# A change to a kernel

A Trainium2 kernel in raw Bass. Each change is traced through the code before it is run; then its result is given, and at the end why.

## The inputs

From the reference program:

~~~python
D_MODEL = 1024
BATCH = 1
SEQ = 2048
DEPTH = 2
CHUNK = 64
HEAD_DIM = 64
RMS_EPS = 1e-6
ATTN_SCALE = HEAD_DIM ** -0.5
A_HEADS = 4
A_V_DIM = 2 * HEAD_DIM
A_QK = A_HEADS * 2 * HEAD_DIM
A_WIDTH = A_HEADS * A_V_DIM
A_Q_BLOCK = 128
B_HEADS = 8
B_KV_HEADS = 2
B_GROUP = B_HEADS // B_KV_HEADS
B_WIDTH = B_HEADS * HEAD_DIM
B_KV = B_KV_HEADS * HEAD_DIM
WINDOW = 128
WINDOW_CHUNKS = WINDOW // CHUNK
T5_BUCKETS = 32
T5_MAX_DIST = 128
C_HEADS = 16
C_WIDTH = C_HEADS * HEAD_DIM
C_LEFT_CHUNKS = 8
C_BAND = (C_LEFT_CHUNKS + 1) * CHUNK
C_REL_CLIP = 128
EVEN_SIZES = (A_QK, A_QK, A_WIDTH, A_WIDTH, B_WIDTH, B_KV, B_KV, B_WIDTH)
EVEN_IN = 2 * A_QK + 2 * A_WIDTH + 2 * B_WIDTH + 2 * B_KV
EVEN_OUT = A_WIDTH + B_WIDTH
ODD_IN = 4 * C_WIDTH
N_EVEN = (DEPTH + 1) // 2
N_ODD = DEPTH // 2
kernel_name = 'chunk_causal_hybrid_diffattn_swa_chunkattn'
_drawn_inputs = setup_inputs
def setup_inputs(seed: int = 0) -> dict:
    key = jax.random.key(seed)
    ks = jax.random.split(key, 12)
    def nrm(k, shape, scale):
        return jax.random.normal(k, shape, jnp.float32) * scale
    return {
        'x': nrm(ks[0], (BATCH, SEQ, D_MODEL), 1.0),
        'norm_g': 1.0 + nrm(ks[1], (DEPTH, D_MODEL), 0.02),
        'final_g': 1.0 + nrm(ks[2], (D_MODEL,), 0.02),
        't5_table': nrm(ks[3], (T5_BUCKETS, A_HEADS + B_HEADS), 0.2),
        'w_in_even': nrm(ks[4], (N_EVEN, D_MODEL, EVEN_IN), D_MODEL ** -0.5),
        'w_out_even': nrm(ks[5], (N_EVEN, EVEN_OUT, D_MODEL), EVEN_OUT ** -0.5),
        'lam_params': nrm(ks[6], (N_EVEN, 4, HEAD_DIM), 0.1),
        'subln_g': 1.0 + nrm(ks[7], (N_EVEN, A_V_DIM), 0.02),
        'sinks': nrm(ks[8], (N_EVEN, B_HEADS), 0.5),
        'w_in_odd': nrm(ks[9], (N_ODD, D_MODEL, ODD_IN), D_MODEL ** -0.5),
        'w_out_odd': nrm(ks[10], (N_ODD, C_WIDTH, D_MODEL), C_WIDTH ** -0.5),
        'c_rel_bias': nrm(ks[11], (N_ODD, C_HEADS, 2 * C_REL_CLIP + 1), 0.2),
    }
def setup_inputs(seed=0):
    import zlib
    import numpy as np
    out = dict(_drawn_inputs(seed))
    spreads = {}
    factors = {'norm_g': 4.019, 'final_g': 7.758, 'subln_g': 8.0, 'sinks': 64.0, 'c_rel_bias': 7.612}
    for name, (base, spread) in spreads.items():
        noise = np.random.default_rng([zlib.crc32(name.encode()), seed]).standard_normal(out[name].shape)
        drawn = base * np.exp(spread * noise) if base else spread * noise
        out[name] = jnp.asarray(drawn.astype(out[name].dtype))
    for name, factor in factors.items():
        out[name] = (out[name] * factor).astype(out[name].dtype)
    return out
~~~

## The kernel

This version passes the check below. Parts that the changes do not touch are left out, as marked.

~~~python
from contextlib import ExitStack
import concourse.bass as bass
from concourse import mybir
F32 = mybir.dt.float32
F32R = mybir.dt.float32r
ALU = mybir.AluOpType
ACT = mybir.ActivationFunctionType
AX = mybir.AxisListType
P = 128
SEQ, D = 2048, 1024
KC = D // P
TILES = SEQ // P
BLK = 512
NBLK = SEQ // BLK
TPB = BLK // P
HD = 64
# ... lines 17 to 25 left out
REL = 383
ROW = 384
SLAB = 256
# ... lines 29 to 51 left out
class Stage:
    def __init__(self, nc, ctx, name, before=None):
        self.nc, self.ctx, self.name, self.before = nc, ctx, name, before
# ... lines 55 to 58 left out
    def sb(self, name, shape, dt=F32):
        return self.ctx.enter_context(self.nc.sbuf_tensor(f"{self.name}_{name}", shape, dt))
    def ps(self, name, shape):
        return self.ctx.enter_context(self.nc.psum_tensor(f"{self.name}_{name}", shape, F32))
# ... lines 63 to 67 left out
def project(nc, before, name, keep, x_dram, g_dram, w_dram, w_loaded, blocks, slabs, scr, held, ahead, src=None, ready=None):
    with ExitStack() as ctx:
        st = Stage(nc, ctx, name, before)
        norm = g_dram is not None
        HK, HT = KC // 2, BLK
        PASSES = SEQ // (2 * HT)
        A11, S2, S1, A12, S3, A22, S4 = range(7)
        own = 14 - len(held)
        own_sb = st.sb("operands", [P, own, HK * HT], F32R)
        places = [place.rearrange("p (c t) -> p c t", c=HK) for place in held + [own_sb[:, i, :] for i in range(own)]]
        a_hi, a_lo = places[0:7], places[7:14]
        w_hi = st.sb("w_hi", [P, 7, HK, P], F32R)
        w_lo = st.sb("w_lo", [P, 7, HK, P], F32R)
        raws = [st.sb("w_raw0", [P, KC * SLAB]) if ready is None else ready.w, st.sb("w_raw1", [P, KC * SLAB])]
        raw = [r[:, :].rearrange("p (c n) -> p c n", c=KC) for r in raws]
        t2 = st.sb("t2", [P, HK, P])
        f_all = st.sb("f", [P, 4, HK * P])
        hi_out = st.sb("hi_out", [P, 2, HT], F32R)
        lo_out = st.sb("lo_out", [P, 2, HT], F32R)
        full_out = st.sb("full_out", [P, 2, HT])
        first_sum, near_sum, far_sum = (st.sb(x, [P, HT]) for x in ("first_sum", "near_sum", "far_sum"))
        XS = 4
        x_sb = st.sb("x", [P, XS if ready is None else 2, D])
        x_buf = [x_sb[:, i, :] for i in range(XS)] if ready is None else [ready.x[:, 0, :], ready.x[:, 1, :], x_sb[:, 0, :], x_sb[:, 1, :]]
# ... lines 92 to 99 stand in the diff
            st.sem(x) for x in ("sq_done", "mean_done", "root_done", "inv_done", "xn_done", "xn_stored"))
        x_turned, cast, split, dve_sums, pool_sums = (st.sem(x) for x in ("x_turned", "cast", "split", "dve_sums", "pool_sums"))
        lent_loaded = st.sem("lent_loaded")
        half_loaded = {o: st.sem(f"half_loaded{o}") for o in ("a11", "a12", "a21", "a22")}
        w_cast, w_made, w_lent = st.sem("w_cast"), st.sem("w_made"), st.sem("w_lent")
        mm_done, copied, taken, act_done, dve_done, v_turned = (
            st.sem(x) for x in ("mm_done", "copied", "taken", "act_done", "dve_done", "v_turned"))
        stored_a, stored_b = st.sems("stored_a", 2), st.sems("stored_b", 2)
        if norm:
            tables, at = x_sb[:, 0:2, :].rearrange("p a b -> p (a b)"), 0
            lam_sb, prod = tables[:, 0:4 * HD].rearrange("p (a d) -> p a d", a=4), tables[:, 4 * HD:6 * HD].rearrange("p (a d) -> p a d", a=2)
            at = 6 * HD
# ... lines 112 to 124 left out
        N = len(slabs)
        G = PASSES * N
        PAIRS = TPB
        PREP = TILES // PASSES if norm else 0
        QUADS = ((0, 0), (1, 1), (1, 0), (0, 1))
        def tile_of(b):
            q, side = divmod(b, 2)
            p, q = divmod(q, PAIRS)
            return p * 2 * TPB + q + (0 if side else TPB)
        LENT = (4, 5)
        HEAD = (A11, S1, A12, S2, S3, A22, S4)
        LAST, NEXT = N - 1, N
        PS, DS = (4, 0) if norm else (3, PAIRS)
        def slot_of(b):
            return b % 2 if b in (6, 7) else b % XS
        def tile_at(b):
            if b in LENT:
                return raws[1][:, (b - LENT[0]) * D:(b - LENT[0] + 1) * D]
            return x_buf[slot_of(b)]
        arrivals = [[b for b in range(2 * PAIRS) if b not in LENT and slot_of(b) == i] + [("prep", j) for j in range(PREP) if j % XS == i]
                    + [2 * PAIRS + i] for i in range(XS)]
        def arrived(eng, b):
# ... lines 147 to 151 left out
        def halves_of(q):
            b = 2 * q if q < 3 * PAIRS // 2 else 2 * (q - 2)
            second, first = tile_at(b), tile_at(b + 1)
            a22 = g_sb[:, q % 2 * HK * P:(q % 2 + 1) * HK * P] if q >= 3 * PAIRS // 2 else second[:, HK * P:D]
            return first[:, 0:HK * P], first[:, HK * P:D], second[:, 0:HK * P], a22
        def operand_of(q, o):
            a11, a12, a21, a22 = halves_of(q)
            return {A11: a11, S2: f_all[:, 2 * (q % 2) + 1, :], S1: f_all[:, 2 * (q % 2), :], A12: a12, S3: a21, A22: a22, S4: a12}[o]
        STEPS = [(0, o) for o in range(6)] + [(1, A11), (0, S4)] + [(1, o) for o in range(1, 7)]
        def turn_at(q, o):
            if q < PAIRS:
# ... lines 163 to 179 stand in the diff
            return slice(q, q + TPB + 1, TPB)
        def block_of(n):
            e, quad = divmod(n, 4)
            p, s = divmod(e, N)
            rows, cols = QUADS[quad]
            return blocks[2 * slabs[s] + cols], p * 2 * HT + rows * HT
        kinds = [block_of(n)[0][0] for n in range(4 * G)]
        seconds = [sum(k != "v" for k in kinds[:n]) for n in range(4 * G + 1)]
        vs = [n for n in range(4 * G) if kinds[n] == "v"]
        v_index = {n: i for i, n in enumerate(vs)}
        V = len(vs) // PASSES
# ... lines 191 to 197 left out
        def quarters(e):
            r = raw[e % 2]
            return r[:, 0:HK, 0:P], r[:, 0:HK, P:SLAB], r[:, HK:KC, 0:P], r[:, HK:KC, P:SLAB]
# ... lines 201 to 205 left out
        def _(pool):
            st.clear_before(pool)
            def load_weights(e):
                first = slabs[e % N] * SLAB
                pool.dma_start(raw[e % 2], w_v[:, :, first:first + SLAB]).then_inc(w_loaded[e % 2], 16)
            def low(e, k):
                pool.wait_ge(w_cast, 7 * e + k + 1)
                nc.gpsimd.tensor_tensor(w_lo[:, k, :, :], w_source(e, k), w_hi[:, k, :, :].bitcast(F32), ALU.subtract).then_inc(w_made, 1)
            def first_weights(e):
# ... lines 215 to 218 left out
                nc.gpsimd.tensor_tensor(b11, b12, b11, ALU.subtract).then_inc(w_made, 1)
                pool.wait_ge(w_made, made_before(e) + 2)
                nc.gpsimd.tensor_tensor(t2[:, :, :], b22, b11, ALU.subtract).then_inc(w_made, 1)
# ... lines 222 to 224 left out
            def third_weights(e):
                b11, b12, b21, b22 = quarters(e)
                low(e, 3)
                nc.gpsimd.tensor_tensor(b12, b22, b12, ALU.subtract).then_inc(w_made, 1)
                low(e, 4)
            def last_weights(e):
                b11, b12, b21, b22 = quarters(e)
                pool.wait_ge(w_made, made_before(e) + 6)
                nc.gpsimd.tensor_tensor(b21, b21, t2[:, :, :], ALU.subtract).then_inc(w_made, 1)
# ... lines 234 to 238 left out
            def sums_of(q):
                a11, a12, a21, a22 = halves_of(q)
                if norm:
                    pool.wait_ge(xn_done, 2 * q + 1)
                    if q >= 2:
                        pool.wait_ge(x_turned, 7 * (q - 1))
                    nc.gpsimd.tensor_tensor(operand_of(q, S1), a21, a22, ALU.add).then_inc(pool_sums, 1)
                    pool.wait_ge(xn_done, 2 * q + 2)
                    pool.wait_ge(pool_sums, PS * q + 1)
                else:
                    pool.wait_ge(dve_sums, q + 1)
                    arrived(pool, 2 * q + 1)
                    if q >= 2:
                        pool.wait_ge(x_turned, 7 * (q - 1))
                nc.gpsimd.tensor_tensor(operand_of(q, S2), operand_of(q, S1), a11, ALU.subtract).then_inc(pool_sums, 1)
                nc.gpsimd.tensor_tensor(a21, a11, a21, ALU.subtract).then_inc(pool_sums, 1)
                pool.wait_ge(x_turned, turn_at(q, A12) + 1)
                pool.wait_ge(pool_sums, PS * q + PS - 2)
                nc.gpsimd.tensor_tensor(a12, a12, operand_of(q, S2), ALU.subtract).then_inc(pool_sums, 1)
            if norm:
                nc.gpsimd.memset(keep["ident"][:, :], 0.0).then_inc(ident_set, 1)
# ... lines 260 to 264 left out
            for q in range(PAIRS):
                sums_of(q)
                if q == LENT[0] // 2:
                    pool.wait_ge(x_turned, 7 * (q + 1))
# ... lines 269 to 275 left out
            def weight_sums(e):
# ... lines 277 to 279 left out
                nc.gpsimd.tensor_tensor(b11, b12, b11, ALU.subtract).then_inc(w_made, 1)
                pool.wait_ge(w_made, made_before(e) + 1)
                nc.gpsimd.tensor_tensor(t2[:, :, :], b22, b11, ALU.subtract).then_inc(w_made, 1)
                nc.gpsimd.tensor_tensor(b12, b22, b12, ALU.subtract).then_inc(w_made, 1)
                pool.wait_ge(w_lent, 4)
                pool.wait_ge(w_made, made_before(e) + 2)
                nc.gpsimd.tensor_tensor(b21, b21, t2[:, :, :], ALU.subtract).then_inc(w_made, 1)
# ... lines 287 to 295 left out
        def _(sp):
            def load_tile(b):
                if b in (6, 7):
                    sp.wait_ge(x_turned, 7)
                if b >= 2 * PAIRS:
                    sp.wait_ge(x_turned, 7 * PAIRS)
# ... lines 302 to 305 left out
            def load_halves(place, o):
                for q in (PAIRS + 2, PAIRS + 3):
# ... lines 308 to 312 left out
                    else:
                        sp.wait_ge(x_turned, turn_at(q - 2, o) + 1)
                        sp.wait_ge(dve_sums, DS + 6)
                    sp.dma_start(half, xn_v[tile_of(2 * q + (place in ("a11", "a12")))][:, at:at + HK * P]).then_inc(half_loaded[place], 16)
            def load_prep(i):
                sp.wait_ge(x_turned, 7 * PAIRS)
# ... lines 319 to 326 left out
            def load_tables():
                sp.wait_ge(x_turned, 7 * PAIRS * PASSES)
# ... lines 329 to 334 left out
                sp.dma_start(keep["sink"][:, :], src["sinks"].partition_broadcast(P)[:, 0]).then_inc(tables_loaded, 16)
# ... lines 336 to 339 left out
            def spread_row(r):
# ... lines 341 to 343 left out
                rows = bass.AP(tensor=one.tensor, offset=one.offset, ap=[[REL, heads], [0, P], [1, REL]])
                sp.dma_start(scr[("skew_a", "skew_b", "skew_c")[r]][:, :, 0:REL], rows).then_inc(rows_spread, 16)
            def store(n):
                (kind, factor, dest, at), first = block_of(n)
                buf, halves = n % 2, (stored_a[n % 2], stored_b[n % 2])
                if kind == "qk":
                    sp.wait_ge(act_done, n + 1)
                    sp.dma_start(qh[at:at + P, first:first + HT], hi_out[:, buf, :].bitcast(F32)).then_inc(stored_a[buf], 16)
                    sp.wait_ge(dve_done, seconds[n + 1])
                    sp.dma_start(ql[at:at + P, first:first + HT], lo_out[:, buf, :].bitcast(F32)).then_inc(stored_b[buf], 16)
                elif kind == "gate":
                    sp.wait_ge(dve_done, seconds[n + 1])
                    for part, sem in enumerate(halves):
                        lo = part * HT // 2
                        sp.dma_start(gt[at:at + P, first + lo:first + lo + HT // 2], hi_out[:, buf, lo:lo + HT // 2].bitcast(F32)).then_inc(sem, 16)
                else:
                    sp.wait_ge(act_done, n + 1)
                    values = hi_out[:, buf, :].bitcast(F32).rearrange("p (t c) -> p t c", c=P)
                    for part, sem in enumerate(halves):
# ... lines 363 to 366 left out
                        else:
                            sp.dma_start(scr[dest][at // HD + part][:, first // P:first // P + TPB, :],
                                         values[:, :, part * HD:(part + 1) * HD]).then_inc(sem, 16)
# ... lines 370 to 374 left out
            for e in range(G):
# ... lines 376 to 381 left out
                if p == 0 and s == N - 3:
                    for b in range(2 * PAIRS, 2 * PAIRS + XS):
                        load_tile(b)
                    load_halves("a22", A22)
                for n in range(4 * e, 4 * e + 4):
                    if e == LAST and n % 4 in (0, 1, 3):
                        load_halves(*{0: ("a11", A11), 1: ("a21", S3), 3: ("a12", S4)}[n % 4])
# ... lines 389 to 406 left out
        def _(act):
# ... lines 408 to 411 left out
            early_junk = full_out[:, :, :].rearrange("p a b -> p (a b)")
            late_junk = f_all[:, 2:4, :].rearrange("p a n -> p (a n)")
            def square_first(q):
                square(2 * q, tile_of(2 * q), early_junk)
            def square_second(q):
                square(2 * q + 1, tile_of(2 * q + 1), hi_out[:, :, :].bitcast(F32).rearrange("p a b -> p (a b)"))
            def root_pair(q):
                act.wait_ge(mean_done, q + 1)
                nc.scalar.activation(root[:, pair_cols(q)], mean[:, pair_cols(q)], ACT.Sqrt).then_inc(root_done, 1)
# ... lines 421 to 428 stand in the diff
            def high_late(o):
                high(PAIRS + 2, o)
                high(PAIRS + 3, o)
            def cast_weights(e, k):
                if e >= G:
                    return
                act.wait_ge(w_loaded[e % 2], 16 * (e // 2 + 1))
# ... lines 436 to 438 left out
                    act.wait_ge(mm_done, 7 * (e - 1) + k + 1)
                nc.scalar.activation(w_hi[:, k, :, :], w_source(e, k), ACT.Copy).then_inc(w_cast, 1)
            def leave(n):
                (kind, factor, dest, at), first = block_of(n)
                buf = n % 2
                if n >= 2:
                    act.wait_ge(stored_a[buf], 16 * (n // 2))
# ... lines 446 to 452 stand in the diff
                    nc.scalar.activation(hi_out[:, buf, :], full_out[:, buf, :], ACT.Copy, scale=factor).then_inc(act_done, 1)
                else:
                    nc.scalar.activation(lo_out[:, buf, :].bitcast(F32), full_out[:, buf, :], ACT.Sigmoid).then_inc(act_done, 1)
            if norm:
                square_first(0)
                square_second(0)
                root_pair(0)
# ... lines 460 to 462 left out
            for q in range(PAIRS):
                high(q, HEAD[0])
                high(q, HEAD[1])
                high(q, HEAD[2])
                high(q, HEAD[3])
                if norm and q + 2 < PAIRS:
                    square_first(q + 2)
                high(q, HEAD[4])
                if norm and q + 2 < PAIRS:
                    square_second(q + 2)
                high(q, HEAD[5])
                high(q, HEAD[6])
# ... lines 475 to 482 left out
            for e in range(G):
                p, s = divmod(e, N)
                last, following = e == LAST, e == NEXT
                turns = [kinds[4 * e + i] == "v" for i in range(4)]
                act.wait_ge(mm_done, 7 * e + 1)
                if e >= 1:
                    act.wait_ge(taken, 6 * (e - 1) + 3)
                nc.scalar.activation(first_sum[:, :], acc[4 * e % 6][:, :], ACT.Copy).then_inc(copied, 1)
# ... lines 491 to 494 left out
                if last:
                    high_early(A11)
                cast_weights(e + 1, 0)
                if following:
                    high_late(S1)
# ... lines 500 to 532 left out
                if following:
                    high_late(S4)
# ... lines 535 to 540 left out
                if last:
                    high_early(S4)
# ... lines 543 to 546 left out
                if last:
                    high_late(S2)
                if p == 0 and norm and 1 <= s <= PREP:
                    t = 2 * TPB + s - 1
                    if s == 1:
                        act.wait_ge(x_turned, 7 * PAIRS)
# ... lines 553 to 557 left out
        def _(dve):
# ... lines 559 to 571 left out
                dve.wait_ge(sq_done, 2 * q + 2)
                mean_of(pair_cols(q))
            def invert_pair(q):
                dve.wait_ge(root_done, q + 1)
                invert(pair_cols(q))
            def scale_one(b):
                if b == 0:
# ... lines 579 to 586 stand in the diff
            def low_late(o):
                low(PAIRS + 2, o)
                low(PAIRS + 3, o)
            def first_sum_of(q):
                a11, a12, a21, a22 = halves_of(q)
                arrived(dve, 2 * q)
                if q >= 2:
                    dve.wait_ge(x_turned, turn_at(q - 2, S1) + 1)
                    dve.wait_ge(pool_sums, 3 * (q - 2) + 1)
                nc.vector.tensor_tensor(operand_of(q, S1), a21, a22, ALU.add).then_inc(dve_sums, 1)
            def early_first_sums():
                dve.wait_ge(x_turned, 7 * PAIRS)
                if norm:
                    dve.wait_ge(sq_done, 2 * PAIRS + PREP)
                for side in range(2):
                    q = PAIRS + side
# ... lines 603 to 605 left out
                    nc.vector.tensor_tensor(operand_of(q, S1), a21, a22, ALU.add).then_inc(dve_sums, 1)
            def early_second_sums():
                for side in range(2):
                    q = PAIRS + side
                    a11, a12, a21, a22 = halves_of(q)
                    dve.wait_ge(dve_sums, DS + 1 + side)
                    nc.vector.tensor_tensor(operand_of(q, S2), operand_of(q, S1), a11, ALU.subtract).then_inc(dve_sums, 1)
            def early_third_sums():
                for side in range(2):
                    a11, a12, a21, a22 = halves_of(PAIRS + side)
                    nc.vector.tensor_tensor(a21, a11, a21, ALU.subtract).then_inc(dve_sums, 1)
            def early_fourth_sums():
                for side in range(2):
                    q = PAIRS + side
                    a11, a12, a21, a22 = halves_of(q)
                    dve.wait_ge(x_turned, turn_at(q, A12) + 1)
                    dve.wait_ge(dve_sums, DS + 3 + side)
                    nc.vector.tensor_tensor(a12, a12, operand_of(q, S2), ALU.subtract).then_inc(dve_sums, 1)
            def late_sums():
                for side in range(2):
                    q = PAIRS + 2 + side
# ... lines 627 to 629 left out
                    dve.wait_ge(x_turned, turn_at(q - 2, S1) + 1)
                    dve.wait_ge(dve_sums, DS + 3 + side)
                    nc.vector.tensor_tensor(operand_of(q, S1), a21, a22, ALU.add).then_inc(dve_sums, 1)
                for side in range(2):
# ... lines 634 to 636 left out
                    dve.wait_ge(x_turned, turn_at(q - 2, S2) + 1)
                    dve.wait_ge(dve_sums, DS + 9 + side)
                    nc.vector.tensor_tensor(operand_of(q, S2), operand_of(q, S1), a11, ALU.subtract).then_inc(dve_sums, 1)
            def late_third_sums():
                for side in range(2):
                    a11, a12, a21, a22 = halves_of(PAIRS + 2 + side)
                    nc.vector.tensor_tensor(a21, a11, a21, ALU.subtract).then_inc(dve_sums, 1)
            def late_fourth_sums():
                for side in range(2):
                    q = PAIRS + 2 + side
                    a11, a12, a21, a22 = halves_of(q)
                    dve.wait_ge(x_turned, turn_at(q, A12) + 1)
                    dve.wait_ge(dve_sums, DS + 11 + side)
                    nc.vector.tensor_tensor(a12, a12, operand_of(q, S2), ALU.subtract).then_inc(dve_sums, 1)
            def low_weights(k):
                dve.wait_ge(w_cast, 7 + k + 1)
                nc.vector.tensor_tensor(w_lo[:, k, :, :], w_source(1, k), w_hi[:, k, :, :].bitcast(F32), ALU.subtract).then_inc(w_lent, 1)
# ... lines 654 to 668 left out
            def fill_last():
# ... lines 670 to 672 left out
                nc.vector.tensor_scalar(row_a, row_a, tab_a[:, far:far + 1], -1.0, ALU.subtract, ALU.mult).then_inc(rows_set, 1)
                nc.vector.tensor_scalar(row_b, row_b, -1.0, None, ALU.mult).then_inc(rows_set, 1)
                nc.vector.tensor_scalar(row_c, row_c, tab_c[:, 0:1], -1.0, ALU.subtract, ALU.mult).then_inc(rows_set, 1)
# ... lines 676 to 680 left out
            def room(n):
                if n < 2:
                    return
                if kinds[n - 2] == "v":
                    dve.wait_ge(v_turned, v_index[n - 2] + 1)
                else:
                    dve.wait_ge(dve_done, seconds[n - 1])
            def second(n):
                (kind, factor, dest, at), first = block_of(n)
                buf = n % 2
                if kind == "v":
                    return
                dve.wait_ge(act_done, n + 1)
                if kind == "qk":
                    nc.vector.scalar_tensor_tensor(out=lo_out[:, buf, :], in0=full_out[:, buf, :], scalar=factor, in1=hi_out[:, buf, :].bitcast(F32),
                                                   op0=ALU.mult, op1=ALU.subtract).then_inc(dve_done, 1)
                else:
                    nc.vector.tensor_tensor(hi_out[:, buf, :].bitcast(F32), full_out[:, buf, :], lo_out[:, buf, :].bitcast(F32), ALU.mult).then_inc(dve_done, 1)
# ... lines 699 to 724 left out
            for e in range(G):
# ... lines 726 to 739 left out
                if e >= 1:
                    dve.wait_ge(taken, 6 * e)
                nc.vector.tensor_tensor(near_sum[:, :], y[:, :], first_sum[:, :], ALU.add).then_inc(taken, 1)
# ... lines 743 to 756 left out
                nc.vector.tensor_copy(full_out[:, n % 2, :], x[:, :]).then_inc(taken, 1)
# ... lines 758 to 770 left out
                nc.vector.tensor_tensor(far_sum[:, :], y[:, :], first_sum[:, :], ALU.add).then_inc(taken, 1)
                room(n + 1)
                dve.wait_ge(taken, 6 * e + 3)
                nc.vector.tensor_tensor(full_out[:, (n + 1) % 2, :], z[:, :], far_sum[:, :], ALU.add).then_inc(taken, 1)
# ... lines 775 to 780 left out
                if e == LAST - 1:
                    early_third_sums()
                if last:
                    low_early(A22)
                    low_late(A11)
                if following:
                    low_late(S4)
                dve.wait_ge(mm_done, 7 * e + 6)
                room(n + 2)
                nc.vector.tensor_tensor(full_out[:, n % 2, :], w[:, :], far_sum[:, :], ALU.add).then_inc(taken, 1)
# ... lines 791 to 797 left out
                nc.vector.tensor_tensor(full_out[:, (n + 1) % 2, :], z[:, :], near_sum[:, :], ALU.add).then_inc(taken, 1)
                if last:
                    low_early(S4)
# ... lines 801 to 803 left out
                if last:
                    low_late(S2)
                    late_third_sums()
                if p == 0 and norm and 2 <= s <= PREP + 1:
                    t = 2 * TPB + s - 2
                    dve.wait_ge(root_done, PAIRS + s - 1)
                    invert(slice(t, t + 1))
# ... lines 811 to 815 left out
                    fill_row(row_a, tab_a, A_HEADS, 1)
                if norm and p == 1 and s in (3, 4):
                    fill_row(row_b, tab_b, B_HEADS, s - 3)
                if norm and p == 1 and s == 5:
                    fill_last()
        @block.tensor
        def _(pe):
            def turn(q, o):
# ... lines 824 to 832 stand in the diff
                    pe.wait_ge(xn_done, 2 * q + 2)
                else:
                    arrived(pe, 2 * q)
                    arrived(pe, 2 * q + 1)
                for o in HEAD:
                    if o == S1 and not norm:
                        pe.wait_ge(dve_sums, q + 1)
                    elif o in (S1, S2, S3, S4):
                        pe.wait_ge(pool_sums, PS * q + PS - {S1: 3, S2: 2, S3: 1, S4: 0}[o])
                    turn(q, o)
            def turn_early(o):
                if o == A11:
                    if vs:
                        pe.wait_ge(act_done, vs[V - 1] + 1)
                    for b in range(2 * PAIRS, 2 * PAIRS + XS):
                        arrived(pe, b)
                if o == S2:
                    pe.wait_ge(taken, 6 * LAST)
                if o in (S1, A12, S3, A22):
                    pe.wait_ge(split, turn_at(PAIRS + 1, {S1: A11, A12: S2, S3: S1, A22: A12}[o]) + 1)
                if o == S4:
                    pe.wait_ge(taken, 6 * LAST + 3)
                if o in (S1, S2, S3, S4):
                    pe.wait_ge(dve_sums, DS + {S1: 2, S2: 4, S3: 6, S4: 8}[o])
                turn(PAIRS, o)
                turn(PAIRS + 1, o)
            def turn_late(o):
                before_o = turn_at(PAIRS + 1, S3) if o == A11 else turn_at(PAIRS + 3, o - 1)
                pe.wait_ge(split, before_o + 1)
                if o in (A11, A12, A22):
                    pe.wait_ge(half_loaded[{A11: "a11", A12: "a12", A22: "a22"}[o]], 32)
                else:
                    pe.wait_ge(dve_sums, DS + 8 + {S1: 2, S2: 4, S3: 6, S4: 8}[o])
                turn(PAIRS + 2, o)
                turn(PAIRS + 3, o)
# ... lines 868 to 879 stand in the diff
                if s == 0:
                    pe.wait_ge(split, turn_at((p + 1) * PAIRS - 1, k) + 1)
                if e == NEXT and k in (2, 5):
                    pe.wait_ge(split, turn_at(PAIRS + 1, S4) + 1)
                if e == 1:
                    pe.wait_ge(w_lent, k + 1)
                else:
                    pe.wait_ge(w_made, made_before(e) + MADE[k])
                if k == 0 and e >= 2:
                    pe.wait_ge(taken, 6 * (e - 2) + 6)
                if k == 1 and e >= 2:
                    pe.wait_ge(taken, 6 * (e - 2) + 5)
                if k == 2 and e >= 1:
                    pe.wait_ge(taken, 6 * (e - 1) + 2)
                if k == 3:
                    pe.wait_ge(copied, e + 1)
                if k == 4:
                    pe.wait_ge(taken, 6 * e + 1)
                if k == 5 and e >= 1:
                    pe.wait_ge(taken, 6 * (e - 1) + 3)
                if k == 6:
                    pe.wait_ge(taken, 6 * e + 4)
                bank = acc[(4 * e + (0, 1, 2, 0, 1, 3, 2)[k]) % 6]
                starts, stops = k in (0, 1, 2, 5), k in (3, 4, 5, 6)
                step = 0
                for c in range(HK):
                    if e == NEXT and c == 2 and k < 6:
                        turn_late(k + 1)
                    for wt, at in ((w_hi, a_hi), (w_hi, a_lo), (w_lo, a_hi)):
                        last = nc.tensor.matmul(bank[:, :], wt[:, k, c, :], at[k][:, c, :], start=starts and step == 0, stop=step == 3 * HK - 1, skip_group_check=True)
# ... lines 910 to 915 left out
            for e in range(G):
# ... lines 917 to 919 left out
                if e == LAST:
                    turn_early(A11)
                for k in range(1, 5):
                    product(e, k)
                    if e == LAST:
# ... lines 925 to 928 left out
                if e == LAST:
                    turn_early(A22)
                    turn_late(A11)
# ... lines 932 to 934 left out
                if e == LAST:
                    turn_early(S4)
# ... lines 937 to 939 left out
class FirstAhead:
# ... lines 941 to 945 left out
    def load(self, eng, part, row, rows, slots):
        cols = slice(0, BLK)
        source = self.scr[part][row:row + 2 * HD, cols].rearrange("(m p) t -> p m t", p=HD)
        eng.dma_start(self.low[rows, slots, cols].bitcast(F32), source).then_inc(self.loaded, 16)
    def keys(self, eng):
        for part, rows in (("qh", slice(0, HD)), ("ql", slice(HD, P))):
# ... lines 952 to 958 left out
class BandAhead:
# ... lines 960 to 962 left out
        self.scr, self.whole = scr, whole
        self.loaded = ctx.enter_context(nc.semaphore("band_ahead"))
    def both(self, eng):
        for x, part in enumerate(("qh", "ql")):
            for slot, row in ((x, 0), (2 + x, C_W)):
                eng.dma_start(self.whole[:, slot, 0:self.COLS].bitcast(F32), self.scr[part][row:row + P, 0:self.COLS]).then_inc(self.loaded, 16)
# ... lines 969 to 973 left out
def diff_attn(nc, before, keep, scr, ssq, share, after, ahead):
    with ExitStack() as ctx:
        st = Stage(nc, ctx, "a", before)
        own = st.sb("own", [P, 6, SEQ], F32R)
# ... lines 978 to 999 left out
        turned = st.ps("turned", [P, BLK])
# ... lines 1001 to 1009 left out
        G = len(steps)
# ... lines 1011 to 1031 left out
        def load_map(eng, h, m, n):
# ... lines 1033 to 1036 left out
            for part_, at, other in ((scr["qh"], 0, HD), (scr["ql"], HD, 0)):
                eng.dma_start(k_sb[b][m][at:at + HD, cols].bitcast(F32), part_[k_at:k_at + HD, cols]).then_inc(loaded, 16)
                eng.dma_start(q_sb[b][m][0][at:at + HD, cols].bitcast(F32), part_[q_at:q_at + HD, cols]).then_inc(loaded, 16)
                eng.dma_start(q_sb[b][m][1][other:other + HD, cols].bitcast(F32), part_[q_at:q_at + HD, cols]).then_inc(loaded, 16)
# ... lines 1041 to 1067 left out
        def _(pool):
# ... lines 1069 to 1073 left out
            nc.gpsimd.memset(bias[0:HD, :, PART - HD:PART], MASKED).then_inc(mask_set, 1)
# ... lines 1075 to 1108 left out
                    last = nc.tensor.transpose(turned[:, t * P:(t + 1) * P], prob[0][g % 3][:, (at + t) * P:(at + t + 1) * P], keep["ident"][:, :])
# ... lines 1110 to 1115 left out
                    last = nc.tensor.transpose(turned[:, t * P:(t + 1) * P], out[:, (n * TPB + t) % SLOTS, :], keep["ident"][:, :])
# ... lines 1117 to 1195 left out
        def _(act):
# ... lines 1197 to 1202 left out
            def leave(g, k):
# ... lines 1204 to 1209 left out
                nc.scalar.activation(prob_t[:, g % 2, at * P:(at + tiles) * P], turned[:, 0:tiles * P], ACT.Copy).then_inc(prob_t_done, 1)
            def out_leaves(n):
# ... lines 1212 to 1214 left out
                nc.scalar.activation(out_t[:, n % 2, :], turned[:, :], ACT.Copy, scale=keep["sub_g"][:, 0:1]).then_inc(out_left, 1)
# ... lines 1216 to 1237 left out
class SmallReady:
    def __init__(self, nc, ctx, keep, scr, share):
        self.nc, self.keep, self.scr, self.share = nc, keep, scr, share
# ... lines 1241 to 1243 left out
        self.loaded, self.keys_loaded, self.bias_loaded, self.masked = (
            ctx.enter_context(nc.semaphore(f"ready_{x}")) for x in ("loaded", "keys_loaded", "bias_loaded", "masked"))
        self.LOADED, self.KEYS_LOADED = 16 * 9, 16 * 4
    def load_keys(self, sp, b, loaded):
        for x, part in enumerate((self.scr["qh"], self.scr["ql"])):
            for at in (0, HD):
                row = 3 * A_W + b * HD
                sp.dma_start(self.share[4 * b + 2 + x][at:at + HD, :].bitcast(F32), part[row:row + HD, :]).then_inc(loaded, 16)
# ... lines 1252 to 1283 left out
class OutputReady:
    def __init__(self, nc, ctx, name, scr, heads, blocks):
        def sb(what, shape):
            return ctx.enter_context(nc.sbuf_tensor(f"{name}_{what}", shape, F32, side="right"))
        self.nc, self.heads, self.earlier = nc, heads, KC - heads // 2
# ... lines 1289 to 1305 left out
def band_attn(nc, before, name, keep, scr, heads, back, q_row, k_row, group, v_dram, skew, o_row, sinks, w_dram, w_loaded, w_hi, w_lo, post, share, ready=None, ssq=None, rms=None, ahead=None):
    with ExitStack() as ctx:
        st = Stage(nc, ctx, name, before)
# ... lines 1309 to 1322 left out
        turned = st.ps("turned", [P, 2, BLK])
# ... lines 1324 to 1342 left out
        PAIRS = HP * TILES
# ... lines 1344 to 1381 left out
        def _(sp):
# ... lines 1383 to 1390 left out
            def store(hp, r):
                n = STORES * hp + r
                sp.wait_ge(o_done, n + 1)
                rows = slice(o_row + hp * P, o_row + (hp + 1) * P)
# ... lines 1395 to 1456 left out
        def _(pe):
            def qk(s):
# ... lines 1459 to 1477 left out
                for lo, hi, tile in cuts:
                    for n, (x, y) in enumerate(((0, 0), (0, 1), (1, 0))):
                        for half in range(2):
                            rows = slice(half * HD, (half + 1) * HD)
# ... lines 1482 to 1484 left out
            def transposes(s):
# ... lines 1486 to 1493 left out
                for n in range(len(upper)):
# ... lines 1495 to 1498 left out
                    for part, (a, t) in enumerate((upper[n], lower[n])):
                        rows = slice(part * HD, (part + 1) * HD)
                        to = turned[:, part, (2 * t + a) * HD:(2 * t + a + 1) * HD] if t < MAIN else turned_far[:, (2 * part + a) * HD:(2 * part + a + 1) * HD]
                        last = nc.tensor.transpose(to, prob[rows, (2 * s + a) % 4, t * P:(t + 1) * P], keep["ident"][rows, rows])
# ... lines 1503 to 1613 left out
def output(nc, before, name, keep, scr, x_dram, w_hi, w_lo, y_dram, norm_dram, gain_dram, post, rms=None, after=None):
    with ExitStack() as ctx:
        st = Stage(nc, ctx, name, before)
# ... lines 1617 to 1625 left out
        acc = [st.ps(f"acc{i}", [P, BLK]) for i in range(4)]
# ... lines 1627 to 1696 left out
        def _(dve):
# ... lines 1698 to 1702 left out
            def split(t):
# ... lines 1704 to 1744 left out
                    last = nc.tensor.transpose(spread[:, c, :], post.wide[:, t % 2, c, :], keep["ident"][:, :])
# ... lines 1746 to 1769 left out
def trunk(nc, src, out):
    scr = {name: nc.dram_tensor(f"scr_{name}", shape, dt, kind="Internal").ap() for name, shape, dt in (
# ... lines 1772 to 1775 left out
    with ExitStack() as ctx:
        keep = {name: ctx.enter_context(nc.sbuf_tensor(f"keep_{name}", shape, F32)) for name, shape in (
# ... lines 1778 to 1780 left out
        def out_weights(where, name):
            return [where.enter_context(nc.sbuf_tensor(f"{name}_{part}", [P, KC, D], F32R, side="right")) for part in ("hi", "lo")]
# ... lines 1783 to 1789 left out
        with ExitStack() as later:
            with ExitStack() as both:
# ... lines 1792 to 1796 left out
                with ExitStack() as near:
# ... lines 1798 to 1802 left out
                    high = mid.enter_context(nc.sbuf_tensor("share0_high", [P, 2, SEQ], F32R, side="right"))
# ... lines 1804 to 1809 left out
            whole = ctx.enter_context(nc.sbuf_tensor("share1", [P, 8, SEQ], F32R))
# ... lines 1811 to 1832 left out
~~~

## The check

Each version is built for the chip and then run in the instruction-level simulator with its race detector on. The run must end, and the outputs must be finite and agree with the reference within bounds. A version can fail by a data race, a semaphore race, a deadlock, NaN or inf, wrong values, a read of memory that it has not written, or a refusal by the build. The simulator fills memory that was never written with NaN and refuses most reads of bytes that still belong to an earlier tile.

## Change 1, to the kernel above

~~~diff
--- before.py
+++ after.py
@@ -92,8 +92,9 @@
         g_sb = st.sb("g", [P, D])
         if norm:
             ssq, mean, root, inv = (st.sb(x, [P, TILES]) for x in ("ssq", "mean", "root", "inv"))
-        turned = [st.ps(f"turned{i}", [P, HK, P]) for i in range(2)]
-        acc = [st.ps(f"acc{i}", [P, HT]) for i in range(6)]
+        turned = st.ps("turned", [P, 2, HT])
+        acc_ps = st.ps("acc", [P, 6, HT])
+        acc = [acc_ps[:, i, :] for i in range(6)]
         g_loaded = st.sem("g_loaded")
         x_loaded = st.sems("x_loaded", XS) if ready is None else ready.x_loaded
         sq_done, mean_done, root_done, inv_done, xn_done, xn_stored = (
@@ -163,17 +164,18 @@
                 return 7 * q + HEAD.index(o)
             return 7 * PAIRS + 2 * STEPS.index((q // 2 % 2, o)) + q % 2
         def bank_of(q, o):
-            at = turn_at(q, o)
-            if q < PAIRS:
-                return (turned[0], turned[1], rows_of(acc[4]), rows_of(acc[5]))[at % 4]
-            late, side = q // 2 % 2, q % 2
-            if late == 0 and o == S4:
-                return rows_of(acc[(4 * LAST + side) % 6])
-            if late == 0 and o in (S2, A12, A22):
-                return rows_of(acc[(4 * LAST + 4 + side) % 6])
-            return turned[side]
-        def rows_of(bank):
-            return bank[:, :].rearrange("p (c t) -> p c t", t=P)
+            return (turned[:, 0, :], turned[:, 1, :], acc[4], acc[5])[turn_at(q, o) % 4]
+        def two_banks(q, o):
+            late = q // 2 % 2
+            if late == 0 and o in (S2, A12, A22, S4):
+                first = (4 * LAST + (0 if o == S4 else 4)) % 6
+                return acc_ps[:, first:first + 2, :]
+            return turned
+        def halves_in(q, o):
+            side = q % 2
+            return two_banks(q, o)[:, :, side * HK * HD:(side + 1) * HK * HD].rearrange("p r (c t) -> p c r t", t=HD)
+        def by_halves(whole):
+            return whole.rearrange("p c (r t) -> p c r t", t=HD)
         def tokens_of(q):
             return slice(q % PAIRS * P, (q % PAIRS + 1) * P)
         def pair_cols(q):
@@ -421,8 +423,11 @@
             def high(q, o):
                 if q >= PAIRS:
                     act.wait_ge(mm_done, 7 * LAST + o + 1)
-                act.wait_ge(x_turned, turn_at(q, o) + 1)
-                nc.scalar.activation(a_hi[o][:, :, tokens_of(q)], bank_of(q, o)[:, :, :], ACT.Copy).then_inc(cast, 1)
+                act.wait_ge(x_turned, turn_at(q if q < PAIRS else q // 2 * 2 + 1, o) + 1)
+                if q < PAIRS:
+                    nc.scalar.activation(a_hi[o][:, :, tokens_of(q)], bank_of(q, o).rearrange("p (c t) -> p c t", t=P), ACT.Copy).then_inc(cast, 1)
+                else:
+                    nc.scalar.activation(by_halves(a_hi[o][:, :, tokens_of(q)]), halves_in(q, o), ACT.Copy).then_inc(cast, 1)
             def high_early(o):
                 high(PAIRS, o)
                 high(PAIRS + 1, o)
@@ -446,7 +451,7 @@
                     act.wait_ge(stored_b[buf], 16 * (n // 2))
                 if kind == "v":
                     act.wait_ge(v_turned, v_index[n] + 1)
-                    nc.scalar.activation(hi_out[:, buf, :].bitcast(F32), turned[v_index[n] % 2][:, :, :].rearrange("p t c -> p (t c)"), ACT.Copy).then_inc(act_done, 1)
+                    nc.scalar.activation(hi_out[:, buf, :].bitcast(F32).rearrange("p (t r c) -> p t r c", r=2, c=HD), turned[:, :, 0:TPB * HD].rearrange("p r (t c) -> p t r c", c=HD), ACT.Copy).then_inc(act_done, 1)
                     return
                 act.wait_ge(taken, taken_at(n))
                 if kind == "qk":
@@ -579,8 +584,12 @@
                     dve.wait_ge(g_loaded, 16)
                 scale(tile_at(b), tile_of(b))
             def low(q, o):
+                own, high = a_lo[o][:, :, tokens_of(q)], a_hi[o][:, :, tokens_of(q)].bitcast(F32)
                 dve.wait_ge(cast, turn_at(q, o) + 1)
-                nc.vector.tensor_tensor(a_lo[o][:, :, tokens_of(q)], bank_of(q, o)[:, :, :], a_hi[o][:, :, tokens_of(q)].bitcast(F32), ALU.subtract).then_inc(split, 1)
+                if q < PAIRS:
+                    nc.vector.tensor_tensor(own, bank_of(q, o).rearrange("p (c t) -> p c t", t=P), high, ALU.subtract).then_inc(split, 1)
+                else:
+                    nc.vector.tensor_tensor(by_halves(own), halves_in(q, o), by_halves(high), ALU.subtract).then_inc(split, 1)
             def low_early(o):
                 low(PAIRS, o)
                 low(PAIRS + 1, o)
@@ -824,9 +833,14 @@
                 at = turn_at(q, o)
                 if at >= 4 and q < PAIRS:
                     pe.wait_ge(split, at - 3)
-                bank, source = bank_of(q, o), operand_of(q, o)
+                source = operand_of(q, o)
                 for c in range(HK):
-                    last = nc.tensor.transpose(bank[:, c, :], source[:, c * P:(c + 1) * P], keep["ident"][:, :])
+                    if q < PAIRS:
+                        last = nc.tensor.transpose(bank_of(q, o)[:, c * P:(c + 1) * P], source[:, c * P:(c + 1) * P], keep["ident"][:, :])
+                        continue
+                    for r in range(2):
+                        rows = slice(r * HD, (r + 1) * HD)
+                        last = nc.tensor.transpose(halves_in(q, o)[:, c, r, :], source[rows, c * P:(c + 1) * P], keep["ident"][rows, rows])
                 last.then_inc(x_turned, 1)
             def turn_head(q):
                 if norm:
@@ -868,12 +882,14 @@
             def turn_values(n):
                 i = v_index[n]
                 pe.wait_ge(taken, taken_at(n))
-                if i % V >= 2:
-                    pe.wait_ge(act_done, vs[i - 2] + 1)
+                if i % V >= 1:
+                    pe.wait_ge(act_done, vs[i - 1] + 1)
                 else:
                     pe.wait_ge(split, 7 * (i // V + 1) * PAIRS)
                 for t in range(TPB):
-                    last = nc.tensor.transpose(turned[i % 2][:, t, :], full_out[:, n % 2, t * P:(t + 1) * P], keep["ident"][:, :])
+                    for r in range(2):
+                        rows = slice(r * HD, (r + 1) * HD)
+                        last = nc.tensor.transpose(turned[:, r, t * HD:(t + 1) * HD], full_out[rows, n % 2, t * P:(t + 1) * P], keep["ident"][rows, rows])
                 last.then_inc(v_turned, 1)
             def product(e, k):
                 p, s = divmod(e, N)
~~~

### Trace

1. Hunks in order.
 - PSUM: two `turned{i}` banks become `turned` [P,2,512]; six `acc{i}` become `acc_ps` [P,6,512], with `acc` a list of slices.
 - `bank_of` now serves q < PAIRS only; `two_banks`, `halves_in` and `by_halves` are new; `rows_of` goes.
 - `high`: waits `x_turned` for the odd pair of the two, and reads two banks for q >= PAIRS.
 - `leave`, kind "v": reads both `turned` banks.
 - `low`: new operand shapes, same `cast` wait.
 - `turn`: eight 64-row transposes for q >= PAIRS.
 - `turn_values`: 64-row transposes; the wait moves from `vs[i - 2]` to `vs[i - 1]`.

2. Space and views. Each 512-float row is 2 KiB, so 2 + 6 rows fill the 8 banks exactly, as before. HK = 4 and HD = 64. Side 0 takes columns 0:256 of each bank and side 1 takes 256:512. `halves_in` is [P,4,2,64] with steps 64, 512 and 1. `first` is (4*LAST)%6 or (4*LAST+4)%6, always even, so at most 4, and `first:first + 2` stays inside six. Before, the banks were `first + side`, so the same pair of banks is borrowed.

3. Are the operands legal? `source[rows, c*P:(c+1)*P]` is [64,128] and the identity is `keep["ident"][rows, rows]`, [64,64] at the same start partition. The output is [128,64] fp32. The same form already stands in `band_attn`, with `prob[rows, ...]` and `ident[rows, rows]`. ScalarE and VectorE see partition plus three free dims (c, r, t), and VectorE has one PSUM input beside SBUF `a_hi`. The Trainium skill's page on DVE scalar operands gives the tensor_tensor layout as three 3-D patterns, which three free dims fit.

4. Do two row tiles meet in one bank? Rows 0:64 always go to r = 0 and rows 64:128 to r = 1. With c = 0, r = 0 writes bank 0; r = 1 writes bank 1; c = 1, r = 0 returns to bank 0 on the same row tile. Side 1 keeps the mapping, and so does `turn_values`. The PSUM page's hazard of different row tiles in one bank is avoided. `last` is the r = 1 transpose; matmuls complete in program order by the tensor engine page, so its increment covers the r = 0 ones.

5. Values of the x path. Partition half r of the source holds tokens 64r..64r+63 of the tile. Its transpose goes to [dim, c, r, t], and `by_halves` of the 128-token slice places it at 64r+t. Check c = 3, r = 1, t = 63 on side 1: PSUM bank 1, column 256+192+63 = 511; destination chunk 3, token 127. Correct. Pairs q < 4 keep the old full transposes, in banks picked by `turn_at % 4`.

6. Values of the v path. Channel half r of token block t goes to `turned[:, r, t*64:...]`. `leave` writes offset t*128 + r*64 + c in `hi_out`. For t = 3, r = 1, c = 63 that is 511, channel 127 of block 3. This is the layout that `store` reads as "(t c)" with c = 128.

7. May TensorE write side 1 while ScalarE reads side 0 of the same banks? `high` for q = 4 waits for `turn_at(5, o) + 1`. For A11 that is 28+1+1 = 30, for S2 32; for q = 6, A11 (step 6), `turn_at(7)` = 28+12+1 = 41, wait 42. Both sides are written before any read. PE issues `turn(PAIRS, o)` and `turn(PAIRS + 1, o)` with no wait between, so the stronger wait makes no cycle.

8. Does the next turn overwrite unread data? `turn_early(S1)` waits for split of (5, A11), 30. A12 waits for (5, S2), S3 for (5, S1), A22 for (5, A12). `turn_late(A11)` waits for (5, S3). Later ones wait for (7, o-1): for S2, 42. Each predecessor is the last user of the same pair of banks, and both sides are done.

9. Borrowed acc banks. S4 takes x and y of LAST after `taken` 6*LAST+3. Products k = 2 and 5 of NEXT land on 4*LAST+6 and +7, the same two banks modulo 6, and wait for split of (5, S4). Products 0 and 1 of NEXT land on the S2/A12/A22 pair; the s == 0 wait for (7, k) is above (5, A22), because step 6 follows step 5. Closed.

10. VectorE against ScalarE. `low(4, o)` waits only for `cast >= turn_at(4, o) + 1`. With A11: cast 29 releases VectorE to read columns 0:256 of both banks, while ScalarE goes on to `high(5, A11)`, reading columns 256:512 of the same banks. Formerly the sides had separate banks. Nothing orders these two reads. The PSUM page says that on silicon two engines reading one bank and quadrant collide, reads against reads included. So this is a real hazard on the chip. For the check, no byte is written by either access and the columns are disjoint; whether its detector counts a pair of reads is not shown. This stays open.

11. V bank reuse. `turned` now holds one v at a time. For i = 1, `turn_values` waits for `vs[0] + 1`, the ScalarE reader of i = 0. At i % V == 0 it waits for split 28 or 56, covering both readers of the x turns. The previous pass's last v is covered by `act_done` `vs[V - 1] + 1` in `turn_early(A11)`, before pass 1's turns.

12. Can that shorter lag deadlock? PE at v i needs `leave` of i-1, which needs `v_turned` i, already incremented by PE, and stores of n-2, which need earlier `act_done` or `dve_done`. `room(n)` looks at v n-2 only. A cycle would need ScalarE to wait for a product after PE's turn of v i before it leaves v i-1. The placement lines of `leave` and `turn_values` are left out, so this is not decided; the printed dependencies form no cycle.

13. Written bits. Each transpose clears bits of its own bank only; nothing accumulates in those banks meanwhile, since acc groups in progress at NEXT sit in other banks. Data of the other side survives, because only bits are cleared.

14. Weighing. Layout, row-tile banks and write-against-read ordering close. The riskiest new access is ScalarE reading side 0 beside TensorE's side 1, closed by `turn_at(q if q < PAIRS else q // 2 * 2 + 1, o) + 1`. The remaining risks are the unordered pair of reads in step 10, which would be a bank conflict if counted, and the unseen placement in step 12. The forecast leans to a pass, with a data race the first alternative.

Verdict before the run: it passes the check (chance of passing: 62 in 100).

### Result

The version failed with a data race.

~~~text
PsumBankConflict: PSUM bank conflict (core 0): DVE READ(p0_turned) and the earlier Activation READ(p0_turned) both use PSUM bank 0, partitions 0-31, and nothing orders them: the earlier instruction is Activation instruction #210 and engine DVE is only synchronized with Activation instructions through #209.
Prior Instruction I-1862 : ACT Activation wait:S[p0_x_turned]>=30 out=[dt.float32r@share0_low_set+128:[[12288, 128], [512, 4], [1, 128]]] in=[dt.float32@p0_turned_set+256:[[1024, 128], [64, 4], [512, 2], [1, 64]], 0, 1, 0] func=ActivationFunctionType.Copy  update:S[p0_cast]++1
Current Instruction I-3080 : DVE TensorTensor wait:S[p0_cast]>=29 out=[dt.float32r@p0_operands_set+2048:[[16384, 128], [512, 4], [1, 128]]] in=[dt.float32@p0_turned_set:[[1024, 128], [64, 4], [512, 2], [1, 64]], dt.float32@share0_low_set:[[12288, 128], [512, 4], [1, 128]]] op=AluOpType.subtract  update:S[p0_split]++1
~~~

## Trying a fix

Step 10 found this fault. VectorE's `low(4, A11)` waits only for `cast` 29, so its read of `p0_turned` meets Activation instruction #210, `high(5, A11)`, at `+256`. A repair must hold both `low` calls until the odd side's `cast`, here 30.

~~~diff
--- before.py
+++ after.py
@@ -586,5 +586,5 @@
             def low(q, o):
                 own, high = a_lo[o][:, :, tokens_of(q)], a_hi[o][:, :, tokens_of(q)].bitcast(F32)
-                dve.wait_ge(cast, turn_at(q, o) + 1)
+                dve.wait_ge(cast, turn_at(q if q < PAIRS else q // 2 * 2 + 1, o) + 1)
                 if q < PAIRS:
                     nc.vector.tensor_tensor(own, bank_of(q, o).rearrange("p (c t) -> p c t", t=P), high, ALU.subtract).then_inc(split, 1)
~~~

Both ScalarE reads of a pair now finish before either VectorE read, and the next turn into those banks waits for `split`, so ScalarE cannot return early. The odd `high` needs no signal from the even `low`: `high` already waits for the odd turn, and both calls share one `mm_done` count. No cycle is added. What remains is the unseen placement of step 12, or a later fault that this stop hid; a pass is likely. Chance of passing: 88 in 100.

The patched version passed the check.

The run confirms that one changed wait removes the reported conflict, and that with it the run ends with values inside the bounds; the patched version was not run on a chip. It cures the fault: for each pair of sides from `PAIRS` on, both ScalarE reads now precede both VectorE reads. It gives up the overlap of VectorE on the even side with ScalarE on the odd side, and keeps the shared banks. The printed code shows no other place to mend. The word "must" in the try was too strong: an odd `high` that waited for the `split` of the even `low` would order the two reported reads as well (not run).

## Why change 1 failed

The Trainium skill's PSUM page decides the case: two engines may not use one bank and 32-partition quadrant at once, two reads of disjoint columns included. Before the change the wait in `low` was enough, because `bank_of` ended in `return turned[side]` (or `acc[(... + side) % 6]`), one bank per side. By that page, where the two reads overlap in time, a chip raises `PSUM_COLLISION` and colliding readers mostly get wrong data (not run on a chip).

The trace in hindsight. Step 10 reached the exact pair of reads, then left it open with "no byte is written by either access and the columns are disjoint". That set bytes and columns against a hazard that goes by bank and quadrant. The printed list of failures does not name bank conflicts, but the result reports this one under a data race.

Step 14 then ranked this certain lack of ordering as a mere alternative and named TensorE beside ScalarE as the riskiest access. The decisive comparison was `act.wait_ge(x_turned, turn_at(q if q < PAIRS else q // 2 * 2 + 1, o) + 1)` in `high` with the unchanged `dve.wait_ge(cast, turn_at(q, o) + 1)` in `low`: the diff strengthened one wait for the shared banks and left the other. The deadlock that step 12 left undecided did not occur: the patched version ran to its end.

To carry over. When a PSUM layout change makes two tiles that had separate banks share them, recheck every cross-engine wait at bank and quadrant level, two reads of disjoint columns included, and see that any two accesses by different engines to one bank and quadrant are ordered, in either direction.
